# A change to a kernel

A Trainium2 kernel in raw Bass. Each change is traced through the code before it is run; then its result is given, and at the end why.

## The inputs

From the reference program:

~~~python
D_MODEL = 1024
BATCH = 1
SEQ = 512
DEPTH = 1
HEAD_DIM = 64
MIX_WIDTH = D_MODEL
ATTN_WIDTH = MIX_WIDTH // 2
ATTN_Q_HEADS = ATTN_WIDTH // HEAD_DIM
ATTN_KV_HEADS = 2
KV_WIDTH = ATTN_KV_HEADS * HEAD_DIM
WINDOW = 128
ATTN_BLOCK = 128
RWKV_WIDTH = MIX_WIDTH // 4
RWKV_HEADS = RWKV_WIDTH // HEAD_DIM
DECAY_LORA = 64
ICLR_LORA = 64
RWKV_LN_EPS = 64e-5
GLA_VAL_WIDTH = MIX_WIDTH // 4
GLA_HEADS = 4
GLA_VAL_DIM = GLA_VAL_WIDTH // GLA_HEADS
GLA_KEY_WIDTH = GLA_VAL_WIDTH // 2
GLA_KEY_DIM = GLA_KEY_WIDTH // GLA_HEADS
GLA_GATE_LORA = 16
GLA_GATE_NORMALIZER = 16.0
GLA_CHUNK = 64
IN_SPLITS = (ATTN_WIDTH, KV_WIDTH, KV_WIDTH, ATTN_WIDTH,
             3 * RWKV_WIDTH, RWKV_WIDTH,
             GLA_KEY_WIDTH, GLA_KEY_WIDTH, GLA_VAL_WIDTH, GLA_VAL_WIDTH)
IN_WIDTH = 2 * ATTN_WIDTH + 2 * KV_WIDTH + 4 * RWKV_WIDTH + 2 * GLA_KEY_WIDTH + 2 * GLA_VAL_WIDTH
NORM_EPS = 1e-6
DEPTH_2 = 2
N_META = 16
BLOCK_Q = 128
ROPE_THETA = 10000.0
RMS_EPS = 1e-6
def setup_inputs(seed=0):
    out = dict(first_inputs(seed))
    for name, value in second_inputs(seed + 1).items():
        if name != "x":
            out[name + "_2"] = value
    return out
def setup_inputs(seed=0):
    import zlib
    import numpy as np
    out = dict(_drawn_inputs(seed))
    spreads = {}
    factors = {'attn_sinks': 4.357,
     'rwkv_mu_w': 8.0,
     'rwkv_a0': 4.001,
     'rwkv_k_k': 5.165,
     'rwkv_k_a': 2.887,
     'rwkv_ln_w': 3.394,
     'rwkv_ln_b': 4.687,
     'gla_gk_b': 3.448,
     'gla_norm_w': 3.373,
     'da_lambda_q1_2': 8.0,
     'da_subln_2': 3.265,
     'dsa_norm_2': 4.327,
     'dsa_idx_k_norm_2': 5.623,
     'ffn_norm_2': 2.877,
     'ffn_conv_b_2': 2.923}
    for name, (base, spread) in spreads.items():
        noise = np.random.default_rng([zlib.crc32(name.encode()), seed]).standard_normal(out[name].shape)
        drawn = base * np.exp(spread * noise) if base else spread * noise
        out[name] = __import__('jax').numpy.asarray(drawn.astype(out[name].dtype))
    for name, factor in factors.items():
        out[name] = (out[name] * factor).astype(out[name].dtype)
    return out
~~~

## The kernel

This version passes the check below. Parts that the changes do not touch are left out, as marked.

~~~python
import math
from contextlib import ExitStack
import numpy as np
from concourse import mybir
P = 128
D = 1024
KT = D // P
T1 = 512
META = 16
T2 = T1 + META
HALF = T2 // 2
KEEP = META - 4
TK = T2 - KEEP
HALF_K = TK // 2
# ... lines 15 to 21 stand in the diff
COLUMNS = [
# ... lines 23 to 36 left out
N_OUT = 8
N_DA = 24
N_DSA = 31
N_UP = 2 * FT
N_DOWN = 3 * KT
S_IN1 = N_ADA
S_SPLIT = S_IN1 + 1
RING1 = RING // 2
S_OUT1 = S_IN1 + N_IN1
S_DA = S_OUT1 + N_OUT
# ... lines 47 to 49 left out
S_DSA = S_DOWN0 + N_DOWN
S_DSAO = S_DSA + N_DSA
S_UP1 = S_DSAO + N_OUT
S_DOWN1 = S_UP1 + N_UP
N_SLOTS = S_DOWN1 + N_DOWN
def build(nc, ins, out_t):
# ... lines 56 to 62 left out
    def sb(name, shape, dt=F32):
        return ctx.enter_context(nc.sbuf_tensor(name, shape, dt))
    def sem(name):
        return ctx.enter_context(nc.semaphore(name))
# ... lines 67 to 78 left out
    psum = ctx.enter_context(nc.psum_tensor("banks", [P, 8, 512], F32))
# ... lines 80 to 162 left out
    g_cols = cg.take(16)
# ... lines 164 to 195 left out
    r_mt = r_n[:, 0, :, :]
# ... lines 197 to 214 left out
    class Overlay:
        def __init__(self):
            self.at = 0
        def take(self, name, at, dims):
            if at > self.at:
                rounded.enter_context(nc.sbuf_tensor("ahead_of_" + name, [P, at - self.at], F32))
            self.at = at + int(np.prod(dims))
            return rounded.enter_context(nc.sbuf_tensor(name, [P, *dims], F32R))
# ... lines 223 to 226 left out
    ring_r = over.take("ring_r", ARENA + RING1 * KT * P, (RING1, KT * P))
# ... lines 228 to 236 stand in the diff
    hn_hi_flat, hn_lo_flat = (x.rearrange("p k t -> p (k t)") for x in (hn_hi, hn_lo))
    second = ExitStack()
    arena2 = second.enter_context(nc.sbuf_tensor("arena2", [P, ARENA2], F32))
# ... lines 240 to 246 left out
    vch_at = cb.at
# ... lines 248 to 271 left out
    qlast = pt.rearrange("p a b -> p (a b)")[:, 0:8 * 32].rearrange("p (k m) -> p k m", k=8)
# ... lines 273 to 275 left out
    second.close()
    heads_out = ExitStack()
    heads_out.enter_context(nc.sbuf_tensor("ahead_of_o_lo", [P, 2 * T2], F32))
    o_lo = heads_out.enter_context(nc.sbuf_tensor("o_lo", [P, KT, T2], F32R))
# ... lines 280 to 289 stand in the diff
    a_lo = third.enter_context(nc.sbuf_tensor("a_lo", [P, FT, T2], F32R))
    u_in = third.enter_context(nc.sbuf_tensor("u_in", [P, 4, T2 + 2], F32))
    u_c = third.enter_context(nc.sbuf_tensor("u_c", [P, 4, T2], F32))
    third.close()
# ... lines 294 to 298 left out
        return prob_flat[:, j, :]
# ... lines 300 to 317 stand in the diff
    block = ctx.enter_context(nc.Block())
    def bank(b, n=T1):
        return psum[:, b, 0:n]
    def pair(g, parts=P):
        return psum[0:parts, 2 * (g % 3):2 * (g % 3) + 2, 0:HALF]
# ... lines 323 to 359 left out
    def items(v, i):
        return v[:, 8 * i:8 * i + 8]
    def eye64(n):
        return rmask[:, 256:320].rearrange("p (a m) -> p a m", a=1).to_broadcast([P, n, 64])
# ... lines 364 to 382 left out
    G_WI, G_QI, G_Q, G_K, G_V = 2, 3, 7, 15, 23
# ... lines 384 to 408 left out
    def item_bank(hd):
        return 6 + DA_ITEMS.index(hd) % 2
    def unit_cols(hd):
        first = DA_UNITS.index((hd, 0))
# ... lines 413 to 415 left out
    LAST_AT = [v for v, (p, n) in enumerate(DSA_UNITS) if p is None]
    def values_done(v):
        return DA_N + v + 1 + sum(x <= v for x in LAST_AT)
    def outputs_done(v):
        return len(DA_ITEMS) + v + 1 + sum(x <= v for x in LAST_AT)
# ... lines 421 to 437 stand in the diff
    def square_sum(v):
# ... lines 439 to 442 left out
        return prob1(1 + k % 2) if v == 2 else sq[:, k % 2, :]
# ... lines 444 to 450 stand in the diff
        OUTPUT = ((META, T2),)
        def both(g, w, x, j, k, first, last, parts=ALL):
            for a, (lo, hi) in enumerate(parts):
                o = psum[:, 2 * (g % 3) + a, 0:hi - lo]
                mm(o, w[0][:, j, :], x[0][:, k, lo:hi], start=first, stop=False)
                mm(o, w[0][:, j, :], x[1][:, k, lo:hi], start=False, stop=False)
                ins_ = mm(o, w[1][:, j, :], x[0][:, k, lo:hi], start=False, stop=last)
            return ins_
        def norm_sum(v, parts=ALL):
            pe.wait_ge(S["sq_used"], (KT - 1) * (v - 1))
# ... lines 461 to 463 left out
        def project(s0, groups, v, free, after=None, parts=ALL, between=None):
# ... lines 465 to 487 left out
        def dsa_attention():
# ... lines 489 to 514 left out
            def values(v):
                p, n = DSA_UNITS[v]
                if v == 0:
                    pe.wait_ge(S["v_tok"], 16)
                pe.wait_ge(S["a_pt"], DA_N + v + 1)
                if v >= 2:
                    pe.wait_ge(S["a_o"], outputs_done(v - 2))
                if p is None:
                    for j, (_, kj) in enumerate(TILES):
                        for g in range(4):
                            e = (4 * n + g) * P
                            last = mm(psum[32 * g:32 * g + 32, 6 + v % 2, 0:P], pt2[0:kj, v % 2, j // 4, j % 4 * P + 32 * g:j % 4 * P + 32 * g + 32],
                                      vtok[0:kj, j, e:e + P], start=j == 0, stop=j == 4)
                else:
                    for j in range(n + 1):
                        for c in range(2):
                            e = p * P + 64 * c
                            last = mm(psum[64 * c:64 * c + 64, 6 + v % 2, 0:P], vtok[:, j, e:e + 64], pt2[:, v % 2, c, j * P:(j + 1) * P],
                                      start=j == 0, stop=j == n)
                last.then_inc(S["a_pv"], 1)
# ... lines 535 to 549 left out
        def da_attention():
# ... lines 551 to 585 left out
            def values(v):
                hd, n = DA_UNITS[v]
                pe.wait_ge(S["a_pt"], v + 1)
                item = DA_ITEMS.index(hd)
                if n in (0, 4) and item >= 2:
                    pe.wait_ge(S["a_o"], item - 1)
                if hd is None:
                    for j, (_, kj) in enumerate(TILES):
                        for g in range(4):
                            r = slice(32 * g, 32 * g + 32)
                            w = pt[:, v % 2, j * P + 32 * g:j * P + 32 * g + 32] if j < 4 else pt_last[0:16, r]
                            last = mm(psum[r, item_bank(hd), 0:2 * P], w, vtok[0:kj, j, 2 * g * P:2 * (g + 1) * P], start=j == 0, stop=j == 4)
                else:
                    for j in range(n + 1):
                        last = mm(psum[:, item_bank(hd), n * P:(n + 1) * P], pt[:, v % 2, j * P:(j + 1) * P], vtok[:, j, hd * P:(hd + 1) * P],
                                  start=j == 0, stop=j == n)
                last.then_inc(S["a_pv"], 1)
# ... lines 603 to 637 left out
        def residual(s0, base, first_free, parts=ALL, first=0):
# ... lines 639 to 651 left out
        def ffn(i, v, s_up, s_down, base, up_parts=ALL, down_parts=ALL):
# ... lines 653 to 754 left out
        project(S_DSA, range(N_DSA), 4, dsa_free, dsa_after, between=index_scores)
# ... lines 756 to 770 left out
        for a in range(2):
            o = psum[:, 2 * ((KT - 1) % 3) + a, 0:T1 // 2]
            for k in range(FT):
                if a == 0 and k % 8 == 0:
                    w.append(slot(N_SLOTS - 3 + k // 8))
# ... lines 776 to 780 left out
            last.then_inc(S["slot_used"], 1)
# ... lines 782 to 803 stand in the diff
        if n < S_DA:
            act.wait_ge(S["slot_used"], n - SPLIT + 1 if n >= S_SPLIT + SPLIT else S_IN1)
# ... lines 806 to 815 stand in the diff
# ... lines 816 to 818 left out
        A(stat2[:, 6:7], ones[:, 0:1], ACT.Sqrt)
# ... lines 820 to 826 stand in the diff
                A(hn_hi[:, k, t], h[:, k, t], ACT.Identity, scale=gain(k)).then_inc(S["x_hi"], 1)
            if k >= 3:
                act.wait_ge(S["sq_used"], (KT - 1) * (v - 2) + k - 2)
            A(square(v, k)[:, t], h[:, k, t], ACT.Square).then_inc(S["norm_sq"], 1)
        def norm_root(v):
            act.wait_ge(S["norm_var"], v + 1)
            A(rs[:, tokens(v)], rs[:, tokens(v)], ACT.Sqrt).then_inc(S["norm_std"], 1)
        def residual(v, s0, parts, base, gain=None, groups=KT):
            for g in range(groups):
                for part in range(parts):
                    ahead(s0 + parts * g + part)
                act.wait_ge(S["res_done"], base + g + 1)
# ... lines 839 to 850 left out
        def output_high(j, base, func=ACT.Copy, **kw):
# ... lines 852 to 941 left out
        def ffn(i, v, s_up):
# ... lines 943 to 946 left out
            for g in range(N_UP):
# ... lines 948 to 953 left out
                elif g:
# ... lines 955 to 962 left out
# ... lines 963 to 970 stand in the diff
# ... lines 971 to 973 left out
        for g in range(16, N_DA):
            ahead(S_DA + g)
        da_attention()
        residual(3, S_DAO, 1, 0, lambda k: col("ffn_norm", k))
        act.dma_start(cosT, ins["cosT"]).then_inc(S["rope_in"], 16)
        act.dma_start(sinT, ins["sinT"]).then_inc(S["rope_in"], 16)
        ffn(0, 3, S_UP0)
        residual(4, S_DOWN0, 3, 8, lambda k: col("dsa_norm", k))
        ahead(S_DSA)
        A(halves(prob1(0)), pair(0), ACT.Square).then_inc(S["once_act"], 1)
        norm_root(4)
        ahead(S_DSA + 1)
        act.wait_ge(S["once_dve"], 4)
        A(k_inv, k_inv, ACT.Sqrt).then_inc(S["once_act"], 1)
        for g in range(2, N_DSA):
            ahead(S_DSA + g)
            for u in range(*IDX_AT.get(g + 1, (0, 0))):
                act.wait_ge(S["i_sc"], u + 1)
                for c in range(2):
                    if u >= 2:
                        act.wait_ge(S["i_acc"], 2 * (u - 2) + c + 1)
                    A(idx_relu(u, c), idx_bank(u, c), ACT.Relu, scale=0.125).then_inc(S["i_relu"], 1)
# ... lines 996 to 1003 left out
        residual(5, S_DSAO, 1, 16, lambda k: col("ffn_norm", 8 + k))
# ... lines 1005 to 1011 stand in the diff
        for a in range(2):
            act.wait_ge(S["res_done"], 24 + KT + a)
            A(square(6, KT - 1)[:, END[a]], h[:, KT - 1, END[a]], ACT.Square).then_inc(S["norm_sq"], 1)
            if a == 0:
                act.wait_ge(S["norm_var"], 7)
                A(rs[:, END[0]], rs[:, END[0]], ACT.Sqrt).then_inc(S["norm_std"], 1)
        act.wait_ge(S["norm_var"], 8)
        A(rs[:, END[1]], rs[:, END[1]], ACT.Sqrt).then_inc(S["norm_std"], 1)
    def weight_low(ve, n):
        ve.wait_ge(S["w_hi_done"], n - S_SPLIT + 1)
# ... lines 1022 to 1033 stand in the diff
                ve.wait_ge(S["x_hi"], KT * v + k + 1)
                V.scalar_tensor_tensor(out=hn_lo[:, k, t], in0=h[:, k, t], scalar=gain(k), in1=hn_hi[:, k, t].bitcast(F32),
                                       op0=ALU.mult, op1=ALU.subtract).then_inc(S["hn_ready"], 1)
            if k:
                ve.wait_ge(S["norm_sq"], KT * v + k + 1)
# ... lines 1039 to 1045 stand in the diff
                V.tensor_scalar(halves(r), psum[:, 6:8, 0:HALF], 1.0 / D, EPS, ALU.mult, ALU.add).then_inc(S["norm_var"], 1)
            elif v == 5:
# ... lines 1048 to 1055 stand in the diff
            st.did(V.tensor_tensor(cosT, cosT, rs[:, :], ALU.mult))
            st.link(V.tensor_tensor(sinT, sinT, rs[:, :], ALU.mult))
        def tables_times(f):
            st.did(V.tensor_scalar(cosT, cosT, f, None, ALU.mult))
# ... lines 1060 to 1068 stand in the diff
            a, b = pair(g), pair(g + 1)
            V.tensor_tensor(halves(rope_t(i, 0)), a, cos2, ALU.mult)
# ... lines 1071 to 1082 stand in the diff
                V.tensor_copy(vtok[0:16, 4, j * P:(j + 1) * P], psum[0:16, 7, 0:P]).then_inc(S["v_tok"], 1)
# ... lines 1084 to 1091 stand in the diff
        def low_half(out, src, hi, gain):
            if gain is None:
                return V.tensor_tensor(out, src, hi.bitcast(F32), ALU.subtract)
            return V.scalar_tensor_tensor(out=out, in0=src, scalar=gain, in1=hi.bitcast(F32), op0=ALU.mult, op1=ALU.subtract)
        def output_low(j, base, gain=None):
            ve.wait_ge(S["o_hi"], base + j + 1)
            low_half(o_lo[:, j, 0:4 * P], turned(j), o_hi[:, j, 0:4 * P], gain).then_inc(S["o_split"], 1)
        def last_low(layer, gain=None):
            ve.wait_ge(S["o_last_hi"], layer + 1)
            low_half(o_lo[:, :, 4 * P:T2], turned_last(), o_hi[:, :, 4 * P:T2], gain).then_inc(S["o_last"], 1)
        def da_attention():
# ... lines 1103 to 1147 left out
            def scale(hd):
# ... lines 1149 to 1187 left out
        def dsa_attention():
            def soft(v):
# ... lines 1190 to 1193 left out
                if p is None:
                    V.tensor_tensor_reduce(out=halves(dsa_prob(v, 0)), in0=psum[:, 2 * (v % 2):2 * (v % 2) + 2, 0:HALF], in1=halves(sel[:, 3, :]),
                                           scale=-0.125, scalar=BIG, op0=ALU.add, op1=ALU.min, accum_out=stat[:, v % 4, 0:1]).then_inc(S["a_max"], 2)
# ... lines 1197 to 1231 left out
            for v in range(N + 2):
# ... lines 1233 to 1238 left out
                if v >= 2:
# ... lines 1240 to 1250 stand in the diff
                elif v == 5:
# ... lines 1252 to 1263 stand in the diff
                ve.wait_ge(S["a_hi_done"], FT * i + m + 1)
                V.tensor_tensor(a_lo[:, m, t], u_c[:, (2 * m + 1) % 4, t], a_hi[:, m, t].bitcast(F32), ALU.subtract).then_inc(S["a_ready"], 1)
            for g in range(N_UP):
                n = N_UP * i + g
                ve.wait_ge(S["slot_used"], s_up + g + 1)
                if i == 0:
# ... lines 1270 to 1279 stand in the diff
                u = u_in[:, g % 4, :]
# ... lines 1281 to 1283 left out
                if g % 2:
                    ve.wait_ge(S["silu_done"], (n + 1) // 2)
                    ve.wait_ge(S["conv_done"], n + 1)
                    V.tensor_tensor(c, u_c[:, (g - 1) % 4, t], c, ALU.mult).then_inc(S["prod_done"], 1)
                elif g:
# ... lines 1289 to 1298 stand in the diff
        for g in range(KT + 2):
# ... lines 1300 to 1306 left out
        ve.wait_ge(S["once_act"], 1)
# ... lines 1308 to 1314 stand in the diff
        for i in range(8):
# ... lines 1316 to 1326 stand in the diff
        V.tensor_scalar(halves(k_other), pair(1), col("idx_norm", 1), col("half_sign"), ALU.mult, ALU.mult).then_inc(S["once_dve"], 1)
        st.link(V.tensor_tensor(k_rs, rs[:, :], rs[:, :], ALU.mult))
        ve.wait_ge(S["once_pe"], 2)
        st.link(V.scalar_tensor_tensor(out=halves(k_inv), in0=psum[:, 6:8, 0:HALF], scalar=1.0 / P, in1=halves(k_rs), op0=ALU.mult, op1=ALU.mult))
        V.tensor_scalar(k_inv, k_inv, EPS, None, ALU.add).then_inc(S["once_dve"], 1)
        scale_tables()
        ve.wait_ge(S["slot_used"], S_DSA + G_WI + 1)
        V.tensor_tensor(halves(wch), pair(G_WI), rs2, ALU.mult).then_inc(S["once_dve"], 1)
        ve.wait_ge(S["once_act"], 3)
        st.link(V.reciprocal(k_inv, k_inv))
# ... lines 1337 to 1344 left out
            last = V.tensor_scalar(wtok[0:w, n - 1, :], psum[0:w, 6, (n - 1) * P:(n - 1) * P + 8], 8.0 ** -0.5, None, ALU.mult)
# ... lines 1346 to 1352 stand in the diff
            x = sel[0:w, n - 1, META:keys(n)]
# ... lines 1354 to 1377 left out
        taken = 0
# ... lines 1379 to 1385 stand in the diff
                        r = slice(64 * c, 64 * c + 64)
                        last = V.tensor_copy(qlast[r, :, 16 * c:16 * c + 16], qs[r, :, 4 * P:T2])
# ... lines 1388 to 1397 left out
        for j in range(8):
            ve.wait_ge(S["slot_used"], S_DSA + G_V + j + 1)
# ... lines 1400 to 1402 left out
            rounds_between(j)
# ... lines 1404 to 1410 stand in the diff
            V.tensor_tensor(h[:, last, END[a]], h[:, last, END[a]], psum[:, 2 * (last % 3) + a, 0:T1 // 2], ALU.add).then_inc(S["res_done"], 1)
        def last_squares(a):
            ve.wait_ge(S["norm_sq"], KT * 7 + a)
            ve.wait_ge(S["sq_used"], last * 4 + last - 1)
            V.tensor_tensor(square_sum(6)[:, END[a]], square_sum(6)[:, END[a]], square(6, last)[:, END[a]], ALU.add).then_inc(S["sq_used"], 1)
        def last_variance(a):
            ve.wait_ge(S["norm_sum"], 7 + a)
            V.tensor_scalar(rs[:, END[a]], psum[:, 6 + a, 0:T1 // 2], 1.0 / D, EPS, ALU.mult, ALU.add).then_inc(S["norm_var"], 1)
        def last_inverse(a):
            ve.wait_ge(S["norm_std"], 7 + a)
            V.reciprocal(rs[:, END[a]], rs[:, END[a]]).then_inc(S["final_done"], 1)
# ... lines 1422 to 1426 left out
                    V.tensor_tensor(h[:, k, END[a]], h[:, k, END[a]], rs[:, END[a]], ALU.mult).then_inc(S["final_done"], 1)
# ... lines 1428 to 1441 left out
    def _(sp):
# ... lines 1443 to 1465 left out
        sp.dma_start(alibi, ins["alibi"]).then_inc(S["tables_in"], 16)
        for n in range(S_IN1 + 6, S_IN1 + 10):
            refill(n)
        sp.dma_start(h[:, :, 0:META], ins["metaT"]).then_inc(S["meta_in"], 16)
        for dst, name in ((bones, "bones"), (causalf[:, :], "causalf"), (rmask[:, :], "rmask"),
                          (lvlmask[:, :, :], "lvlmask"), (glamask[:, :, :], "glamask"), (diagmask[:, :], "diagmask"), (gblock[:, :], "gblock"),
                          (reset64[:, :], "reset64"), (reset128[:, :], "reset128")):
            sp.dma_start(dst, ins[name]).then_inc(S["consts_in"], 16)
        for n in range(S_IN1 + 10, S_DA):
            refill(n)
            j = n - S_IN1 - 20
            if 0 <= j < N_GATE:
# ... lines 1478 to 1484 stand in the diff
                m = 4 * ((i - 8) % 2 if i < 10 else (i - 10) % 4) + r
                dst = (qi_sb if i < 10 else qs if i < 14 else kz)[:, m // 2, :]
# ... lines 1487 to 1500 stand in the diff
        for a in range(2):
            for k in range(0, KT, 4 - 2 * a):
                store(a, k, k + 4 - 2 * a)
        sp.wait_ge(S["out_stored"], 16 * 6)
    @block.tensor
    def _(pe):
# ... lines 1507 to 1510 left out
        def split_slot(n):
            pe.wait_ge(*split_of(n))
# ... lines 1513 to 1548 left out
        def in1(item, g, between=None):
# ... lines 1550 to 1586 left out
        def s1_scores(u):
            n, g = units[u]
            lo = max(0, n - 1) * P
# ... lines 1590 to 1629 left out
        for g in range(12, N_IN1):
            def between(k, at=8 * (g - 12)):
# ... lines 1632 to 1641 left out
        def spread_columns(out, src):
            for n in range(4):
                for s in range(2):
                    last = mm(out[64 * s:64 * s + 64, n * P:(n + 1) * P], src[:, 2 * n + s:2 * n + s + 1].to_broadcast([P, 64]), ident[:, :],
                              start=True, stop=True)
            return last
# ... lines 1648 to 1730 left out
        pe.wait_ge(S["r_inputs"], 6)
# ... lines 1732 to 1739 stand in the diff
        pe.wait_ge(S["g_done"], 2)
# ... lines 1741 to 1802 left out
        for i in range(2):
# ... lines 1804 to 1807 left out
            last.then_inc(S["r_ups"], 1)
            pe.wait_ge(S["r_wtsb"], i + 1)
# ... lines 1810 to 1812 left out
            last.then_inc(S["r_mps"], 1)
        for i in range(2):
            pe.wait_ge(S["r_usb"], i + 1)
# ... lines 1816 to 1818 left out
                last = both_heads(lambda s: r_out(i, 2, c, s), r_tok[:, m, 2, :], r_tok[:, m, 3, :], start=False)
# ... lines 1820 to 1826 stand in the diff
                pe.wait_ge(S["r_ssb"], i + 1 if c == 1 else r_last(i, c - 1))
                both_heads(lambda s: r_out(i, 1 if c % 2 else 3, 0, s), r_mt[:, m, :], r_s[:, m, :]).then_inc(S["r_sps"], 1)
        for i in range(2):
            pe.wait_ge(S["r_ssb"], r_last(i, 6))
# ... lines 1831 to 1833 left out
            last.then_inc(S["r_dps"], 1)
        for i in range(2):
            pe.wait_ge(S["r_dsb"], i + 1)
# ... lines 1837 to 1870 left out
            g.tensor_tensor(g_half(e, lv, 0), edge, b[:, :, 0:1 << lv], ALU.subtract).then_inc(S["g_diff"], 1)
# ... lines 1872 to 1895 left out
    def _(act):
        A = nc.scalar.activation
# ... lines 1898 to 1927 left out
        def ahead(g):
            act.wait_ge(S["slot_used"], S_IN1 + g + 1)
            weight_high(act, S_IN1 + g + SPLIT)
# ... lines 1931 to 2023 left out
        A(r_dec, sg, ACT.Copy, scale=-math.exp(-0.5)).then_inc(S["r_pointwise"], 1)
# ... lines 2025 to 2033 left out
        A(r_cols[:, 0:16], r_cols[:, 0:16], ACT.Sqrt).then_inc(S["r_pointwise"], 1)
        act.wait_ge(S["r_inputs"], 3)
        A(r_e[:, E_DEC], r_dec, ACT.Exp).then_inc(S["r_pointwise"], 1)
        for c in range(4):
            act.wait_ge(S["g_ops"], c + 1)
            A(g_o[:, 0:2, c * P:(c + 1) * P], psum[:, c % 2, 0:2 * P].rearrange("p (j t) -> p j t", j=2), ACT.Copy).then_inc(S["g_ost"], 1)
        act.wait_ge(S["g_ost"], 4)
        for j in range(2):
# ... lines 2042 to 2048 stand in the diff
            A(r_tok[:, m:m + 2, :, :], psum[:, 4 * (k % 2) + 3, :].rearrange("p (u q m) -> p u q m", u=2, q=4), ACT.Copy).then_inc(S["r_toksb"], 1)
        def r_copy(dst, i, b, **kw):
            return A(items(dst, i), r_bank(i, b).rearrange("p (u m) -> p u m", u=8), ACT.Copy, **kw)
        for lv in range(6):
            for i in range(2):
                if lv:
                    act.wait_ge(S["r_tps"], 2 * lv + i + 1)
                    r_copy(r_t, i, 0).then_inc(S["r_tsb"], 1)
                if lv < 4:
                    r_tokens(2 * lv + i)
        for i in range(2):
            act.wait_ge(S["r_wps"], i + 1)
# ... lines 2061 to 2079 left out
        for i in range(2):
            act.wait_ge(S["r_norm_dve"], i + 3)
            A(r_cols[:, 16 + 8 * i:24 + 8 * i], r_cols[:, 16 + 8 * i:24 + 8 * i], ACT.Sqrt).then_inc(S["r_norm_act"], 1)
        act.wait_ge(S["g_done"], 2)
# ... lines 2084 to 2088 left out
        for g in range(N_OUT):
            act.wait_ge(S["slot_used"], S_OUT1 + g + 1)
            if g + SPLIT < N_OUT:
                weight_high(act, S_OUT1 + g + SPLIT)
            if g < N_OUT - 1:
# ... lines 2094 to 2100 stand in the diff
        act_block2(act)
    @block.vector
    def _(ve):
        V = nc.vector
# ... lines 2105 to 2108 left out
        V.tensor_scalar(rs[:, 0:T1], bank(1), 1.0 / D, 1e-6, ALU.mult, ALU.add).then_inc(S["norm_var"], 1)
# ... lines 2110 to 2140 left out
            V.tensor_tensor(h1_lo(k), h1[:, k, 1:T1 + 1], h1_hi(k).bitcast(F32), ALU.subtract).then_inc(S["hn_ready"], 1)
# ... lines 2142 to 2158 left out
        V.scalar_tensor_tensor(out=norm_tmp[:, 0:T1], in0=gz, scalar=-1.0, in1=gz, op0=ALU.mult, op1=ALU.min).then_inc(S["g_absz"], 1)
        weight_low(ve, S_IN1 + 8 + SPLIT)
        ve.wait_ge(S["g_ln"], 1)
        st.link(V.scalar_tensor_tensor(out=gz, in0=gz, scalar=0.0, in1=norm_tmp[:, 0:T1], op0=ALU.min, op1=ALU.subtract))
# ... lines 2163 to 2212 left out
                V.tensor_tensor_scan(g_b, reset128[:, :], gz, 0.0, ALU.mult, ALU.add).then_inc(S["g_cum"], 1)
# ... lines 2214 to 2219 left out
        V.tensor_tensor(g_d[:, 1, :].rearrange("p (n w) -> p n w", w=P), b128[:, :, P - 1:P].to_broadcast([P, 4, P]), b128, ALU.subtract).then_inc(S["g_cum"], 1)
# ... lines 2221 to 2223 left out
            V.tensor_tensor(g_kl[:, lv % 2, :], gk, g_e(lv), ALU.mult).then_inc(S["g_lvl"], 1)
# ... lines 2225 to 2253 left out
        V.tensor_tensor(g_kd, gk, g_d[:, 1, :], ALU.mult).then_inc(S["g_qk"], 1)
        g_level(1)
        ve.wait_ge(S["g_exp"], 5)
        V.tensor_tensor(g_qe, gq, g_d[:, 0, :], ALU.mult).then_inc(S["g_qk"], 1)
# ... lines 2258 to 2306 left out
        def first_level(i):
            ve.wait_ge(S["r_masked"], 4 * i + 4)
            V.tensor_tensor(items(r_n[:, 0], i), items(r_pr, i)[:, :, 0, :], lvlmask[:, 0:1, :].to_broadcast([P, 8, 64]), ALU.mult).then_inc(S["r_n0"], 1)
        for j in range(2):
            ve.wait_ge(S["g_osum"], j + 1)
            V.tensor_scalar(g_cols[:, 8 * j:8 * j + 8], psum[:, 6 + j, 0:8], 1.0 / 64, 1e-5, ALU.mult, ALU.add).then_inc(S["g_ovar"], 1)
# ... lines 2313 to 2324 stand in the diff
        for b in range(4, 8):
            masked(b)
        first_level(1)
        for i in range(2):
            ve.wait_ge(S["r_n0"], i + 1)
            V.tensor_tensor(items(r_x, i)[:, :, 1, :], items(r_n[:, 0], i), eye64(8), ALU.add)
            ve.wait_ge(S["r_tps"], i + 1)
            V.tensor_tensor(items(r_x, i)[:, :, 0, :], r_bank(i, 0).rearrange("p (u m) -> p u m", u=8), eye64(8), ALU.add).then_inc(S["x_upd"], 1)
        for lv in range(1, 5):
            for i in range(2):
                for b in range(2):
                    ve.wait_ge(S["r_xps"], 4 * (lv - 1) + 2 * i + b + 1)
                    ve.wait_ge(S["x_upd"], i + 1 if lv == 1 else 2 + 4 * (lv - 2) + 2 * i + b + 1)
                    x = r_x[:, 8 * i + 4 * b:8 * i + 4 * b + 4]
                    V.tensor_tensor(x, x, r_bank(i, 1 + b).rearrange("p (u a m) -> p u a m", u=4, a=2), ALU.add).then_inc(S["x_upd"], 1)
        for i in range(2):
            ve.wait_ge(S["r_xps"], 16 + i + 1)
            x = items(r_x, i)[:, :, 1, :]
            V.tensor_tensor(x, x, r_bank(i, 1).rearrange("p (u m) -> p u m", u=8), ALU.add).then_inc(S["x_upd"], 1)
        def r_whole(i, b, n=8):
            return r_bank(i, b)[:, 0:64 * n].rearrange("p (u m) -> p u m", u=n)
        for i in range(2):
            ve.wait_ge(S["r_wps"], 2 + 2 * i + 1)
            V.tensor_scalar(items(r_wtt, i), r_whole(i, 0), -1.0, None, ALU.mult).then_inc(S["r_wtsb"], 1)
# ... lines 2349 to 2355 stand in the diff
                            r_el[:, 8 * i:8 * i + 7].rearrange("p (u o) -> p u o", o=1).to_broadcast([P, 7, 64]), ALU.mult).then_inc(S["r_ssb"], 1)
        for c in range(1, 7):
            for i in range(2):
                m = 8 * i + c
                ve.wait_ge(S["r_sps"], 2 * (c - 1) + i + 1)
                V.scalar_tensor_tensor(out=r_s[:, m + 1, :], in0=r_bank(i, 1 if c % 2 else 3)[:, 0:64], scalar=r_el[:, m:m + 1], in1=r_s[:, m + 1, :],
                                       op0=ALU.mult, op1=ALU.add).then_inc(S["r_ssb"], 1)
        for i in range(2):
            ve.wait_ge(S["r_dps"], i + 1)
            V.tensor_tensor(items(r_u, i), r_whole(i, 0), items(r_ub, i), ALU.add).then_inc(S["r_dsb"], 1)
# ... lines 2366 to 2368 left out
            V.tensor_tensor(mix_lo(k), mix[:, k, :], mix_hi(k).bitcast(F32), ALU.subtract).then_inc(S["hn_ready"], 1)
# ... lines 2370 to 2395 left out
            V.tensor_tensor(hn1[:, 0, 0:T1], hn1[:, 0, 0:T1], hn1[:, g, 0:T1], ALU.add).then_inc(S["y_sum"], 1)
# ... lines 2397 to 2429 left out
def _layout(a):
# ... lines 2431 to 2463 left out
    weights = np.concatenate(streams, axis=0)
# ... lines 2465 to 2474 left out
    parts = {
# ... lines 2476 to 2534 left out
def kernel(**inputs):
# ... lines 2536 to 2539 left out
    ins = {k[3:]: nc.dram_tensor(k, v.shape, mybir.dt.from_np(v.dtype), kind="ExternalInput").ap() for k, v in arrays.items()}
# ... lines 2541 to 2545 left out
~~~

## The check

Each version is built for the chip and then run in the instruction-level simulator with its race detector on. The run must end, and the outputs must be finite and agree with the reference within bounds. A version can fail by a data race, a semaphore race, a deadlock, NaN or inf, wrong values, a read of memory that it has not written, or a refusal by the build. The simulator fills memory that was never written with NaN and refuses most reads of bytes that still belong to an earlier tile.

## Change 1, to the kernel above

~~~diff
--- before.py
+++ after.py
@@ -15,7 +15,7 @@
 FFN = 2816
 FT = FFN // P
 RING = 8
-RAW = 4
+W_RING = 4
 SPLIT = 2
 BIG = 1e30
 LAMBDA_INIT = 0.8 - 0.6 * math.exp(0.0)
@@ -228,9 +228,8 @@
     h1_r = over.take("h1_r", ARENA + RING * KT * P, (KT, T1 + 1))
     rounded.close()
     ARENA2 = 29376
-    raw = sb("raw", [P, RAW, KT * P])
-    w_hi = sb("w_hi", [P, SPLIT, KT * P], F32R)
-    w_lo = sb("w_lo", [P, SPLIT, KT * P], F32R)
+    w_hi = sb("w_hi", [P, W_RING, KT * P], F32R)
+    w_lo = sb("w_lo", [P, W_RING, KT * P], F32R)
     hn_hi = sb("hn_hi", [P, KT, T2], F32R)
     hn_lo = sb("hn_lo", [P, KT, T2], F32R)
     sq = sb("sq", [P, 2, T2])
@@ -280,10 +279,6 @@
     heads_out.enter_context(nc.sbuf_tensor("ahead_of_o_hi", [P, ARENA2 - 8 * 2 * T2 - 10 * T2], F32))
     o_hi = heads_out.enter_context(nc.sbuf_tensor("o_hi", [P, KT, T2], F32R))
     heads_out.close()
-    early = ExitStack()
-    early.enter_context(nc.sbuf_tensor("ahead_of_w_third", [P, vch_at], F32))
-    w_third = early.enter_context(nc.sbuf_tensor("w_third", [P, 2, KT * P], F32R))
-    early.close()
     third = ExitStack()
     third.enter_context(nc.sbuf_tensor("tables_again", [P, 2 * T2], F32))
     a_hi = third.enter_context(nc.sbuf_tensor("a_hi", [P, FT, T2], F32R))
@@ -300,18 +295,19 @@
     def dsa_prob(v, c):
         return prob_flat[:, v % 4 * 2 + c, :] if v % 4 < 2 else prob_more[:, (v % 4 - 2) * 2 + c, :]
     w_loaded = [sem(f"w_loaded{r}") for r in range(RING)]
-    raw_loaded = [sem(f"raw_loaded{r}") for r in range(RAW)]
+    hi_loaded = [sem(f"hi_loaded{r}") for r in range(W_RING)]
+    lo_summed = [sem(f"lo_summed{r}") for r in range(W_RING)]
     names = """once_dve once_pe once_act r_sums r_pointwise r_inputs r_norm_pe r_norm_dve r_norm_act slot_used params_in x_in consts_in meta_in out_stored dve_step act_step
         c_in c_silu x_in_2 cond_in ada_copied ada_cols lora_in gate_in gate_used norm_sq norm_sum norm_var norm_std hn_ready shift_diff lora_scaled
         lora_done in1_evac zeroed zero_cols
         s1_scores s1_soft s1_exp s1_prob s1_trans s1_pt s1_pv s1_out v1_trans v1_tok
-        g_absz g_ln g_cum g_diff tables_in g_exp g_lvl g_score g_taken g_zero g_tr g_trc g_qk g_sc g_sd g_ops g_ost g_osq g_osum g_ovar g_ostd g_oinv g_orow g_done
+        g_absz g_ln g_cum g_diff tables_in g_exp g_lvl g_score g_taken g_zero g_tr g_trc g_qk g_sc g_sd g_ops g_ost g_osq g_osum g_ovar g_done
                    r_prod r_masked r_tokps r_toksb
-        r_n0 r_nready r_tps r_tsb r_xps x_upd r_wps r_wsb r_wtsb r_mps r_msb r_ups r_usb r_kps r_sps r_ssb r_dps r_dsb r_yps r_ysb
+        r_n0 r_nready r_tps r_tsb r_xps x_upd r_wps r_wsb r_wtsb r_mps r_ups r_usb r_kps r_sps r_ssb r_dps r_dsb r_yps r_ysb
                 r_done x1_done
             rope_in rope_read rope_done v_ch v_tr v_tok a_sc a_max a_exp a_prob a_tr a_pt a_pv a_o
             hd_sq hd_sum hd_var hd_std hd_tr o_last_tr o_last_hi o_last hd_done res_done u_evac conv_done silu_done a_ready
-            w_hi_done w_split_d w_split_p sq_used x_hi o_hi o_split prod_done a_hi_done final_done y_sum
+            w_hi_done w_split_d w_negated sq_used x_hi o_hi o_split prod_done a_hi_done final_done y_sum
                     i_sc i_relu i_acc sel_done sel_spread q_last""".split()
     scattered = [sem(f"scattered{i}") for i in range(2)]
     S = {n: sem(n) for n in names}
@@ -421,17 +417,13 @@
     HIGH_UNITS = {(None, 1): (0, 4), **{(p, 3): (p, p + 1) for p in range(4, 7)}}
     def hn_base(v):
         return KT * (v + 1)
-    POOL_SLOTS = (S_DA + 2, *range(S_DSA + 3, S_DSAO + 2))
     def split_of(n):
-        if n in POOL_SLOTS:
-            return S["w_split_p"], POOL_SLOTS.index(n) + 1
-        return S["w_split_d"], n - S_SPLIT + 1 - sum(m < n for m in POOL_SLOTS)
+        return S["w_split_d"], n - S_SPLIT + 1
+    def w_turn(n):
+        return (n - S_DA) % W_RING, 16 * ((n - S_DA) // W_RING + 1)
     def split_at(n):
-        if n == S_DA + 2:
-            return w_third[:, 0, :], w_third[:, 1, :]
-        if n == N_SLOTS - 1:
-            return hn_hi_flat[:, 0:KT * P], hn_lo_flat[:, 0:KT * P]
-        return w_hi[:, (n - S_DA) % SPLIT, :], w_lo[:, (n - S_DA) % SPLIT, :]
+        r = w_turn(n)[0]
+        return w_hi[:, r, :], w_lo[:, r, :]
     END = (slice(META, META + T1 // 2), slice(META + T1 // 2, T2))
     def tokens(v):
         return slice((0, KEEP, META)[max(0, v - 4)], T2)
@@ -444,7 +436,8 @@
     def tensor_block2(pe):
         mm = nc.tensor.matmul
         def slot(n):
-            pe.wait_ge(*split_of(n))
+            r, count = w_turn(n)
+            pe.wait_ge(lo_summed[r], count)
             return [w.rearrange("p (k m) -> p k m", k=KT) for w in split_at(n)]
         ALL = ((0, HALF), (HALF, T2))
         KEPT = ((KEEP, KEEP + HALF_K), (KEEP + HALF_K, T2))
@@ -782,22 +775,36 @@
         last_sum(1)
     def pool_block2(pool):
         g = nc.gpsimd
-        def weight_rest(n):
-            pool.wait_ge(S["w_hi_done"], n - S_SPLIT + 1)
-            hi, lo = split_at(n)
-            g.tensor_tensor(lo, raw[:, (n - S_DA) % RAW, :], hi.bitcast(F32), ALU.subtract).then_inc(S["w_split_p"], 1)
+        def high_load(n):
+            if n >= N_SLOTS:
+                return
+            if n >= S_DA + W_RING:
+                pool.wait_ge(S["slot_used"], n - W_RING + 1)
+            g.dma_start(split_at(n)[0], ins["weights"][n]).then_inc(hi_loaded[w_turn(n)[0]], 16)
+        def low_sum(n):
+            if n >= N_SLOTS:
+                return
+            pool.wait_ge(S["w_negated"], n - S_DA + 1)
+            g.dma_start(split_at(n)[1], ins["weights"][n], accum_op=ALU.add).then_inc(lo_summed[w_turn(n)[0]], 16)
         def output_rests(base):
             for k in range(KT):
                 pool.wait_ge(S["o_hi"], base + k + 1)
                 g.tensor_tensor(o_lo[:, k, :], oT[:, k, :], o_hi[:, k, :].bitcast(F32), ALU.subtract).then_inc(S["o_split"], 1)
-        weight_rest(POOL_SLOTS[0])
+        pool.wait_ge(S["hn_ready"], 3 * KT)
+        for n in range(S_DA, S_DA + W_RING):
+            high_load(n)
+        for n in range(S_DA, S_DA + W_RING - 1):
+            low_sum(n)
         pool.wait_ge(S["norm_var"], 3)
         g.memset(da_qlast, 0.0).then_inc(S["zeroed"], 1)
-        pool.wait_ge(S["norm_var"], 5)
-        g.memset(qlast, 0.0).then_inc(S["zeroed"], 1)
-        for n in POOL_SLOTS[1:]:
-            weight_rest(n)
-        output_rests(8)
+        for n in range(S_DA, N_SLOTS):
+            if n == S_DSA + 6:
+                pool.wait_ge(S["norm_var"], 5)
+                g.memset(qlast, 0.0).then_inc(S["zeroed"], 1)
+            if n == S_DSAO:
+                output_rests(8)
+            low_sum(n + W_RING - 1)
+            high_load(n + W_RING)
     def weight_high(act, n):
         if n >= N_SLOTS:
             return
@@ -806,10 +813,11 @@
             act.wait_ge(*ring_loaded(n))
             nc.scalar.activation(ring_hi(n), ring_slot(n), ACT.Copy).then_inc(S["w_hi_done"], 1)
             return
-        act.wait_ge(S["slot_used"], S_DA if n == S_DA + 2 else S_DOWN1 if n == N_SLOTS - 1 else max(S_DA, n - SPLIT + 1))
-        j = n - S_DA
-        act.wait_ge(raw_loaded[j % RAW], 16 * (j // RAW + 1))
-        nc.scalar.activation(split_at(n)[0], raw[:, j % RAW, :], ACT.Copy).then_inc(S["w_hi_done"], 1)
+        r, count = w_turn(n)
+        act.wait_ge(hi_loaded[r], count)
+        if n < S_DA + W_RING:
+            act.wait_ge(S["slot_used"], S_DA)
+        nc.scalar.activation(split_at(n)[1], split_at(n)[0].bitcast(F32), ACT.Copy, scale=-1.0).then_inc(S["w_negated"], 1)
     def act_block2(act):
         A = nc.scalar.activation
         st = Steps(act, S["act_step"])
@@ -820,7 +828,7 @@
         act.dma_start(cosT, ins["cosT"]).then_inc(S["rope_in"], 16)
         act.dma_start(sinT, ins["sinT"]).then_inc(S["rope_in"], 16)
         def ahead(n):
-            weight_high(act, n + SPLIT)
+            weight_high(act, n + W_RING - 1)
         def norm_tile(v, k, gain):
             t = tokens(v)
             if v < 6:
@@ -963,8 +971,7 @@
         def to_k(m):
             return kz[:, m // 2, :]
         for i in range(8):
-            if i:
-                ahead(S_DA + 2 * i)
+            ahead(S_DA + 2 * i)
             if i:
                 scatter(i - 1, (i - 1) % 4, to_plain_q if i <= 4 else to_k)
             ahead(S_DA + 2 * i + 1)
@@ -1005,7 +1012,6 @@
         ffn(1, 5, S_UP1)
         A(stat2[:, 6:7], ones[:, 0:1], ACT.Sqrt)
         residual(6, S_DOWN1, 3, 24, groups=KT - 1)
-        weight_high(act, N_SLOTS - 1)
         for k in range(KT - 1):
             A(h[:, k, META:T2], h[:, k, META:T2], ACT.Identity, scale=col("final_norm", k)).then_inc(S["x_hi"], 1)
         act.wait_ge(S["sq_used"], (KT - 1) * 4 + KT - 3)
@@ -1022,12 +1028,6 @@
         nc.vector.tensor_tensor(ring_lo(n), ring_slot(n), ring_hi(n).bitcast(F32), ALU.subtract).then_inc(S["w_split_d"], 1)
     def vector_block2(ve, st):
         V = nc.vector
-        def weight_low(n):
-            if n >= N_SLOTS:
-                return
-            ve.wait_ge(S["w_hi_done"], n - S_SPLIT + 1)
-            hi, lo = split_at(n)
-            V.tensor_tensor(lo, raw[:, (n - S_DA) % RAW, :], hi.bitcast(F32), ALU.subtract).then_inc(S["w_split_d"], 1)
         def norm_tile(v, k, gain):
             t = tokens(v)
             if v < 6:
@@ -1039,7 +1039,7 @@
                 if k > 1:
                     ve.wait_ge(S["sq_used"], (KT - 1) * (v - 2) + k - 1)
                 V.tensor_tensor(square_sum(v)[:, t], square_sum(v)[:, t], square(v, k)[:, t], ALU.add).then_inc(S["sq_used"], 1)
-        def norm_scale(v, between=None):
+        def norm_scale(v):
             ve.wait_ge(S["norm_sum"], v + 1)
             r = rs[:, tokens(v)]
             if v < 5:
@@ -1048,8 +1048,6 @@
                 V.tensor_scalar(halves(r), psum[:, 6:8, 0:HALF_K], 1.0 / D, EPS, ALU.mult, ALU.add).then_inc(S["norm_var"], 1)
             else:
                 V.tensor_scalar(r, psum[:, 6, 0:T1], 1.0 / D, EPS, ALU.mult, ALU.add).then_inc(S["norm_var"], 1)
-            if between is not None:
-                weight_low(between)
             ve.wait_ge(S["norm_std"], v + 1)
             st.link(V.reciprocal(r, r))
         def scale_tables():
@@ -1060,9 +1058,7 @@
             st.link(V.tensor_scalar(sinT, sinT, f, None, ALU.mult))
         rs2 = halves(rs[:, :])
         cos2, sin2 = halves(cosT), halves(sinT)
-        def rope(i, s0, g, lows=True):
-            if lows and g:
-                weight_low(s0 + g + 2)
+        def rope(i, s0, g):
             ve.wait_ge(S["slot_used"], s0 + g + 2)
             if i >= 2:
                 ve.wait_ge(scattered[i % 2], 128 * (i // 2))
@@ -1071,12 +1067,10 @@
             V.tensor_tensor(halves(rope_t(i, 1)), b, sin2, ALU.mult)
             V.tensor_tensor(halves(rope_t(i, 2)), a, sin2, ALU.mult)
             V.tensor_tensor(halves(rope_t(i, 3)), b, cos2, ALU.mult).then_inc(S["rope_read"], 1)
-            if lows and g:
-                weight_low(s0 + g + 3)
             ve.wait_ge(S["rope_read"], i + 1)
             V.tensor_tensor(rope_t(i, 0), rope_t(i, 0), rope_t(i, 1), ALU.subtract)
             V.tensor_tensor(rope_t(i, 3), rope_t(i, 3), rope_t(i, 2), ALU.add).then_inc(S["rope_done"], 1)
-        def values(s0, g0, base, lows):
+        def values(s0, g0, base):
             def to_tokens(j):
                 ve.wait_ge(S["v_tr"], base + j + 1)
                 V.tensor_copy(vtok[:, 0:4, j * P:(j + 1) * P], psum[:, 6, :].rearrange("p (n m) -> p n m", n=4))
@@ -1084,8 +1078,6 @@
             for j in range(8):
                 ve.wait_ge(S["slot_used"], s0 + g0 + j + 1)
                 V.tensor_tensor(halves(vch[:, j % 2, :]), pair(g0 + j), rs2, ALU.mult).then_inc(S["v_ch"], 1)
-                if lows:
-                    weight_low(s0 + g0 + j + 2)
                 if j:
                     to_tokens(j - 1)
             to_tokens(7)
@@ -1240,11 +1232,7 @@
                     out(v - 2)
         def residual(v, s0, parts, base, gain=None, groups=KT):
             for g in range(groups):
-                for part in range(parts):
-                    n = s0 + parts * g + part
-                    if part < parts - 1:
-                        weight_low(n + 2)
-                ve.wait_ge(S["slot_used"], n + 1)
+                ve.wait_ge(S["slot_used"], s0 + parts * (g + 1))
                 x = h[:, g, tokens(v)]
                 if v < 5:
                     V.tensor_tensor(halves(x), halves(x), pair(g), ALU.add).then_inc(S["res_done"], 1)
@@ -1252,12 +1240,11 @@
                     V.tensor_tensor(halves(x), halves(x), kept_pair(g), ALU.add).then_inc(S["res_done"], 1)
                 else:
                     V.tensor_tensor(x, x, kept_bank(g), ALU.add).then_inc(S["res_done"], 1)
-                weight_low(n + 2)
                 norm_tile(v, g, gain)
         def ffn(i, v, s_up, s_down, base, gain=None):
             if i == 0:
                 st.link(V.memset(u_in[:, :, 0:2], 0.0))
-            norm_scale(v, s_up + 2)
+            norm_scale(v)
             t = tokens(v + 1)
             taps = [slice(t.start + j, T2 + j) for j in range(3)]
             def product_rest(m):
@@ -1270,10 +1257,6 @@
                     V.tensor_tensor(halves(u_in[:, g % 4, 2:T2 + 2]), pair(g), rs2, ALU.mult).then_inc(S["u_evac"], 1)
                 else:
                     V.tensor_tensor(halves(u_in[:, g % 4, KEEP + 2:T2 + 2]), kept_pair(g), halves(rs[:, KEEP:T2]), ALU.mult).then_inc(S["u_evac"], 1)
-                if g == 0:
-                    weight_low(s_up + 3)
-                elif g > 1:
-                    weight_low(s_up + g + 2)
                 ve.wait_ge(S["u_evac"], n + 1)
                 w = [col("conv_w", 3 * N_UP * i + N_UP * j + g) for j in range(3)]
                 c = u_c[:, g % 4, t]
@@ -1289,10 +1272,8 @@
                     product_rest(g // 2 - 1)
             product_rest(FT - 1)
             residual(v + 1, s_down, 3, base, gain, KT - i)
-        weight_low(S_DA)
         ve.wait_ge(S["norm_sum"], 2)
         V.tensor_scalar(rs[:, 0:T1], bank(1), 1.0 / D, 1e-6, ALU.mult, ALU.add).then_inc(S["norm_var"], 1)
-        weight_low(S_DA + 1)
         ve.wait_ge(S["norm_std"], 2)
         st.link(V.reciprocal(rs[:, 0:T1], rs[:, 0:T1]))
         scaled = st.n
@@ -1308,7 +1289,7 @@
         st.link(V.tensor_tensor(stat2[:, 4:5], stat2[:, 3:4], stat2[:, 2:3], ALU.subtract))
         st.did(V.tensor_scalar(stat2[:, 4:5], stat2[:, 4:5], -LAMBDA_INIT, None, ALU.add))
         st.link(V.tensor_scalar(stat2[:, 5:6], col("subln"), 1.0 - LAMBDA_INIT, None, ALU.mult))
-        norm_scale(2, S_DA + 3)
+        norm_scale(2)
         ve.wait_ge(S["rope_in"], 32)
         st.did(V.scalar_tensor_tensor(out=cosT, in0=cosT, scalar=-0.125, in1=rs[:, :], op0=ALU.mult, op1=ALU.mult))
         st.link(V.scalar_tensor_tensor(out=sinT, in0=sinT, scalar=-0.125, in1=rs[:, :], op0=ALU.mult, op1=ALU.mult))
@@ -1316,11 +1297,11 @@
             if i == 4:
                 tables_times(-8.0)
             rope(i, S_DA, 2 * i)
-        values(S_DA, 16, 0, True)
+        values(S_DA, 16, 0)
         da_attention()
         residual(3, S_DAO, 1, 0, lambda k: col("ffn_norm", k))
         ffn(0, 3, S_UP0, S_DOWN0, 8, lambda k: col("dsa_norm", k))
-        norm_scale(4, S_DSA + 2)
+        norm_scale(4)
         ve.wait_ge(S["rope_in"], 64)
         ve.wait_ge(S["slot_used"], S_DSA + 2)
         V.tensor_scalar(halves(k_own), pair(0), col("idx_norm", 0), None, ALU.mult)
@@ -1346,7 +1327,7 @@
         last.then_inc(S["once_dve"], 1)
         ve.wait_ge(S["once_dve"], 7)
         for i in range(2):
-            rope(8 + i, S_DSA, G_QI + 2 * i, lows=False)
+            rope(8 + i, S_DSA, G_QI + 2 * i)
         def index_sums(u):
             n, p = IDX_UNITS[u]
             w = TILES[n][1]
@@ -1379,7 +1360,7 @@
         for g in range(9, G_V + 1):
             if g % 2:
                 i = 10 + (g - 9) // 2
-                rope(i, S_DSA, g - 2, lows=False)
+                rope(i, S_DSA, g - 2)
                 if i == 16:
                     ve.wait_ge(S["zeroed"], 3)
                     for c in range(2):
@@ -1404,7 +1385,6 @@
         dsa_attention()
         residual(5, S_DSAO, 1, 16, lambda k: col("ffn_norm", 8 + k))
         ffn(1, 5, S_UP1, S_DOWN1, 24)
-        weight_low(N_SLOTS - 1)
         last = KT - 1
         def last_residual(a):
             ve.wait_ge(S["slot_used"], N_SLOTS - 2 + a)
@@ -1478,7 +1458,6 @@
                 if j:
                     sp.wait_ge(S["gate_used"], j)
                 sp.dma_start(gate_w, ins["gate_w"][j]).then_inc(S["gate_in"], 16)
-        SCATTER_AFTER = {S_DSA + 10 + 2 * (i - 8): i for i in range(8, 18)}
         def dsa_scatter(i):
             sp.wait_ge(S["rope_done"], i + 1)
             for r in range(4):
@@ -1487,14 +1466,8 @@
                 for half, src in enumerate((rope_t(i, 0), rope_t(i, 3))):
                     at = 64 * (m % 2) + 32 * half
                     sp.dma_start(dst[at:at + 32], src[32 * r:32 * r + 32, :]).then_inc(scattered[i % 2], 16)
-        sp.wait_ge(S["hn_ready"], 3 * KT)
-        for r in range(RAW):
-            sp.dma_start(raw[:, r, :], ins["weights"][S_DA + r]).then_inc(raw_loaded[r], 16)
-        for j in range(RAW, N_SLOTS - S_DA):
-            sp.wait_ge(*split_of(S_DA + j - RAW))
-            sp.dma_start(raw[:, j % RAW, :], ins["weights"][S_DA + j]).then_inc(raw_loaded[j % RAW], 16)
-            if S_DA + j in SCATTER_AFTER:
-                dsa_scatter(SCATTER_AFTER[S_DA + j])
+        for i in range(8, 18):
+            dsa_scatter(i)
         def store(a, k, end):
             sp.wait_ge(S["final_done"], (KT + 1) * a + 1 + end)
             sp.dma_start(out_t[:, k:end, END[a].start - META:END[a].stop - META], h[:, k:end, END[a]]).then_inc(S["out_stored"], 16)
@@ -1732,8 +1705,8 @@
         for m in range(8):
             products(m)
         for j in range(2):
-            pe.wait_ge(S["g_oinv"], j + 1)
-            spread_columns(bank(6 + j), g_cols[:, 8 * j:8 * j + 8]).then_inc(S["g_orow"], 1)
+            pe.wait_ge(S["g_ovar"], 2 + j + 1)
+            spread_columns(bank(6 + j), g_cols[:, 8 * j:8 * j + 8]).then_inc(S["g_osum"], 1)
         pe.wait_ge(S["r_inputs"], 7)
         for m in range(8, 12):
             products(m)
@@ -1820,7 +1793,7 @@
             last.then_inc(S["r_kps"], 1)
         for i in range(2):
             pe.wait_ge(S["r_wsb"], 3 + i)
-            pe.wait_ge(S["r_msb"], i + 1)
+            pe.wait_ge(S["r_wtsb"], 2 + i + 1)
         for c in range(1, 7):
             for i in range(2):
                 m = 8 * i + c
@@ -2042,7 +2015,7 @@
             A(g_o_sq(j), g_o[:, j, :], ACT.Square).then_inc(S["g_osq"], 1)
         for j in range(2):
             act.wait_ge(S["g_ovar"], j + 1)
-            A(g_cols[:, 8 * j:8 * j + 8], g_cols[:, 8 * j:8 * j + 8], ACT.Sqrt).then_inc(S["g_ostd"], 1)
+            A(g_cols[:, 8 * j:8 * j + 8], g_cols[:, 8 * j:8 * j + 8], ACT.Sqrt).then_inc(S["g_osq"], 1)
         def r_tokens(k):
             act.wait_ge(S["r_tokps"], k + 1)
             m = 2 * TURNS[k]
@@ -2094,7 +2067,7 @@
                 A(y1(g), bank(OUT_BANKS[g]), ACT.Copy)
             A(hn1[:, g, 0:T1], bank(OUT_BANKS[g]), ACT.Square).then_inc(S["norm_sq"], 1)
         A(y1(N_OUT - 1), bank(OUT_BANKS[N_OUT - 1]), ACT.Copy)
-        for n in range(S_DA, S_DA + SPLIT + 1):
+        for n in range(S_DA, S_DA + W_RING - 1):
             weight_high(act, n)
         act.wait_ge(S["norm_var"], 2)
         A(rs[:, 0:T1], rs[:, 0:T1], ACT.Sqrt).then_inc(S["norm_std"], 1)
@@ -2313,12 +2286,12 @@
         masked(0)
         masked(1)
         for j in range(2):
-            ve.wait_ge(S["g_ostd"], j + 1)
-            V.reciprocal(g_cols[:, 8 * j:8 * j + 8], g_cols[:, 8 * j:8 * j + 8]).then_inc(S["g_oinv"], 1)
+            ve.wait_ge(S["g_osq"], 2 + j + 1)
+            V.reciprocal(g_cols[:, 8 * j:8 * j + 8], g_cols[:, 8 * j:8 * j + 8]).then_inc(S["g_ovar"], 1)
         masked(2)
         masked(3)
         for j in range(2):
-            ve.wait_ge(S["g_orow"], j + 1)
+            ve.wait_ge(S["g_osum"], 2 + j + 1)
             st.link(V.scalar_tensor_tensor(out=g_kl[:, j, :], in0=bank(6 + j), scalar=col("gla_norm"), in1=g_o[:, j, :], op0=ALU.mult, op1=ALU.mult))
             V.tensor_tensor(mix[:, 6 + j, :], g_kl[:, j, :], ggate[:, j, :], ALU.mult).then_inc(S["g_done"], 1)
         first_level(0)
@@ -2349,7 +2322,7 @@
         st.link(V.memset(r_s.rearrange("p (i c) m -> p i c m", i=2)[:, :, 0, :], 0.0))
         for i in range(2):
             ve.wait_ge(S["r_mps"], i + 1)
-            V.tensor_tensor(items(r_mt, i), r_whole(i, 0), eye64(8), ALU.add).then_inc(S["r_msb"], 1)
+            V.tensor_tensor(items(r_mt, i), r_whole(i, 0), eye64(8), ALU.add).then_inc(S["r_wtsb"], 1)
         for i in range(2):
             ve.wait_ge(S["r_kps"], i + 1)
             V.tensor_tensor(r_s[:, 8 * i + 1:8 * i + 8], r_whole(i, 2, 7),
~~~

### Trace

1. The hunks, in order.
   - `RAW` becomes `W_RING = 4`.
   - `raw` [4 slots], `w_hi` [2] and `w_lo` [2] become `w_hi` [4] and `w_lo` [4].
   - `w_third` goes.
   - Semaphores `hi_loaded[r]`, `lo_summed[r]` and `w_negated` arrive; `raw_loaded`, `w_split_p`, `g_ostd`, `g_oinv`, `g_orow` and `r_msb` go.
   - `split_of` and `split_at` lose their special slots; `w_turn` is new.
   - PE `slot` waits on `lo_summed[r]`.
   - Pool gains `high_load` and `low_sum`; its memsets and `output_rests(8)` move into the slot loop.
   - ACT `weight_high` negates hi into lo; `ahead` looks 3 slots on instead of 2; `ahead(S_DA)` is now called; the explicit last call goes.
   - DVE loses every `weight_low` of block 2.
   - SP loses the weight loads and keeps ten `dsa_scatter` calls.
   - GLA and RWKV waits move onto `g_ovar`, `g_osum`, `g_osq` and `r_wtsb`.

2. Space and old contents. The old order was four slots of raw, two of hi, two of lo; the new one is four of hi, four of lo, so the total stays 8 x 4096 B per partition. New `w_hi` takes the bytes of `raw`, whose first load waited for `hn_ready` 3*KT; Pool now waits for the same count. New `w_lo` takes the bytes of old `w_hi` and `w_lo`, whose writes waited for `slot_used` S_DA; ACT keeps `if n < S_DA + W_RING: act.wait_ge(S["slot_used"], S_DA)`. Removing `w_third` and the `hn_hi_flat` slot only removes aliases.

3. Operands of the DMAs. `g.dma_start(split_at(n)[0], ins["weights"][n])` has a float32r destination and therefore casts; the Trainium skill's DMA page allows cast and accumulate only on the GpSimd path, and both transfers are issued there. It does not say whether one transfer may combine the two on float32r. This stays a residual doubt about the build.

4. Ring by hand, with slot j = n - S_DA. j=0: hi into r=0, `hi_loaded[0]` 16; ACT writes -hi to lo, `w_negated` 1; Pool adds the weights, `lo_summed[0]` 16; PE waits for 16. j=4: `high_load` waits for `slot_used` >= S_DA+1, so PE has finished both halves of r=0; `hi_loaded[0]` reaches 32. ACT waits for 32, then overwrites lo. The full 16 means that the data has landed, and only one transfer per semaphore is in flight. Is the read-modify-write of lo ordered after ACT? `pool.wait_ge(S["w_negated"], n - S_DA + 1)` closes that.

5. Coverage and progress. ACT negates j=0,1,2 before `norm_var` 2; `ahead(S_DA)` does j=3, and each later call does one more. The last seven-group residual reaches `ahead(N_SLOTS-4)`, which treats N_SLOTS-1, so the dropped explicit call is not missed. Pool's first pass: high 0..3, low 0..2, wait `norm_var` 3, low 3, then high 4 after slot 0. At DA index 2i+4, ACT needs slot 2i used; besides `lo_summed` and the `hn` tiles and squares finished before this loop, PE needs only the reads of rope i-2. No cycle appears.

6. Moved Pool work. The `qlast` memset at S_DSA+6 follows `high_load(S_DSA+9)`, which waits for `slot_used` S_DSA+6, and is needed only at i == 16 through `zeroed` 3. `output_rests(8)` at S_DSAO comes after low S_DSAO+2 and high S_DSAO+3; both depend on DSA projections only, so ACT gets to its attention and `o_hi` rises. Low S_DSAO+3 follows, while slots S_DSAO..+2 are already ready for PE.

7. Merged semaphores. `g_ovar`: DVE makes 1,2 by variance and 3,4 by reciprocal; ACT waits for 1,2 and PE for 3,4. `g_osq`: ACT makes squares 1,2 and roots 3,4; DVE waits for 3,4. `g_osum`: PE makes sums 1,2 and rows 3,4. `r_wtsb`: DVE makes 1,2 and then 3,4; PE waits for 3,4. Each has one incrementing engine in one order.

8. Waits that disappeared with the old `weight_high`. Previously ACT itself waited for `slot_used` >= `max(S_DA, n - SPLIT + 1)`. With `ahead(m)` treating m+2, that was `slot_used` >= m+1: group m finished. Now `ahead(m)` treats m+3 and waits for its `hi_loaded`; that load waited for m+3-4+1 = m, so only group m-1 is finished. Does any ACT code use the old, stronger order?

9. In `act_block2` these lines stand together: `ahead(S_DSA)`, then `A(halves(prob1(0)), pair(0), ACT.Square).then_inc(S["once_act"], 1)`, then `norm_root(4)`. The Square reads `pair(0)`, PSUM banks 0 and 1, which PE writes in `project(S_DSA, range(N_DSA), 4, ...)` for group 0. Before, `ahead(S_DSA)` treated S_DSA+2 and waited for `slot_used` S_DSA+1, which is group 0 complete.

10. After the change, `ahead(S_DSA)` treats S_DSA+3. Its `hi_loaded` comes from `high_load(S_DSA+3)`, issued after `slot_used` >= S_DSA, which is the last down slot of layer 0. Could another wait order the read? The preceding `residual(4, S_DOWN0, 3, 8, ...)` waits for `res_done` up to 16, DVE's addition of the last down group. That comes before the last of the group 0 products, which need the hn tile made from it. Pool's preceding `low_sum(S_DSA+2)` waits only on ACT's earlier negation. `norm_root(4)`, with its `norm_var` wait, comes after the Square. Nothing makes ACT wait for group S_DSA.

11. DVE's reader of the same pair is guarded: `ve.wait_ge(S["slot_used"], S_DSA + 2)` stands before `k_own`. ACT has no counterpart. PE writes and ACT reads of banks 0 and 1 on all partitions are unordered. The PSUM page calls such a meeting of two engines in one bank and quadrant a collision; if they miss each other, ACT can square an older group.

12. Remaining places. `residual` on ACT waits for `res_done` itself; index relus wait for `i_sc`; the last squares wait for `res_done`. ACT's `ffn` body is partly left out. SP's scatters wait for `rope_done` and no longer need slots.

13. Weighing. The weight ring holds together, and block 1's renamed waits hold. The unordered read of `pair(0)` by ACT is present on every schedule, because the only edge from group S_DSA to the Square was the removed `slot_used` wait. Float32r accumulation in a DMA could be refused at build, but no line shows it. The forecast is a data race in PSUM at the start of the DSA projection.

Verdict before the run: it fails with a data race (chance of passing: 5 in 100).

### Result

The version failed with a data race.

~~~text
PsumBankConflict: PSUM bank conflict (core 0): Activation READ(banks) and the earlier PE WRITE(banks) both use PSUM bank 0, partitions 0-31, and nothing orders them: the earlier instruction is PE instruction #7472 and engine Activation is only synchronized with PE instructions through #7427.
Prior Instruction I-8480 :  PE Matmult out=[dt.float32@banks_set:[[4096, 128], [1, 264]]] in=[dt.float32r@hn_hi_set+3696:[[4224, 128], [1, 264]], dt.float32r@w_lo_set+896:[[4096, 128], [1, 128]]] start_tensor_calc=False stop_tensor_calc=True tile_size=(128, 128) tile_position=(0, 0) 
Current Instruction I-16134 : ACT Activation out=[dt.float32@arena2_set+11584:[[29376, 128], [1, 528]]] in=[dt.float32@banks_set:[[4096, 128], [512, 2], [1, 264]], 0, 1, 0] func=ActivationFunctionType.Square  update:S[once_act]++1
~~~

## Trying a fix

Steps 8 to 11 found this fault. I-16134 is the Square of `pair(0)`; I-8480 is a PE write of 264 columns in bank 0 through `w_lo`. ACT is synchronized only through PE instruction #7427, before #7472. The Square needs its own wait for group `S_DSA`.

~~~diff
--- before.py
+++ after.py
@@ -988,4 +988,5 @@
         residual(4, S_DOWN0, 3, 8, lambda k: col("dsa_norm", k))
         ahead(S_DSA)
+        act.wait_ge(S["slot_used"], S_DSA + 1)
         A(halves(prob1(0)), pair(0), ACT.Square).then_inc(S["once_act"], 1)
         norm_root(4)
~~~

`slot_used` at `S_DSA + 1` means that PE has finished both halves of group 0, so the Square follows every write of the pair. PE needs only `lo_summed[0]` there, and ACT negated that slot in the preceding residual, so no cycle appears. The other printed PSUM readers have their own waits. What remains is a lost order in a left-out ACT line, or wrong values from the casting and accumulating DMAs, neither settled by a run that stopped here. Chance of passing: 77 in 100.

The patched version passed the check.

The pass confirms that the added wait orders the Square after group `S_DSA`; the patched version was not run on a chip. The patch cures the fault, gives up no part of the change, and no other printed place needs mending. "PE needs only `lo_summed[0]` there" is false: group 0 also reads the `hn` tiles. ACT and DVE finish those in the residual before, so there is still no cycle.

## Why change 1 failed

The rule that decides comes from the PSUM page of the Trainium skill: accesses of two engines to one bank and quadrant must be ordered. Before the change, `act.wait_ge(S["slot_used"], ...)` in `weight_high` gave that order as a by-product of freeing a slot. By the same page a real overlap on a chip raises `PSUM_COLLISION` and can give the reader wrong data.

The trace in hindsight. Steps 8 to 10 decided it; their arithmetic holds on a recount. Step 1 is false in "its memsets and `output_rests(8)` move into the slot loop": only the `qlast` memset and `output_rests(8)` move, while the `da_qlast` memset stays before the loop. Step 5's "PE needs only the reads of rope i-2" rests on left-out PE lines. The failing run shows that the build accepts the accumulate into float32r, the doubt of step 3. The patched version's pass bears out the ring, the Pool order and the merged semaphores in the simulator only.

To carry over. When a ring is deepened and its slot-free wait moves to another engine, recompute the count that each helper call still guarantees, and check every access after such a call, a read or a write, in PSUM or in SBUF, that relied on the old count.
